# Hybrid layer: pooled mixing, selected-key paged attention and product-key experts

A Trainium2 kernel in raw Bass, and a series of changes to it. Each change is traced through the code, then its result is given.

The kernel normalizes prompt and sample tokens, projects them, rotates queries and keys, attends over keys chosen by an index score (cached pages for the samples), and adds a layer of product-key experts. Each engine runs its own instruction stream, and named semaphores are all that orders one stream against another. The gpsimd queue loads the gains, page table and the constants of `early_loads`, and the sync and scalar queues load most of the rest. The tensor engine multiplies into PSUM banks, which the vector and scalar engines empty into SBUF. The experts run in phases of 32 steps: for each step of nine tokens the vector and gpsimd engines build one-hot weights in two alternating slots, `spread` turns them into PSUM sums, and `collect` reduces these into `g_phase`.

## The inputs

The reference program's inputs, by name, type and shape:

~~~text
x_prompt: float32 [1, 256, 1024]
x_sample: float32 [8, 4, 1024]
cache_k: float32 [1, 80, 128, 128]
cache_v: float32 [1, 80, 128, 128]
cache_ik: float32 [1, 80, 128, 64]
state_pool: float32 [1, 8, 15, 512]
page_table: int32 [8, 8]
norm1_g: float32 [1, 1024]
w_in: float32 [1, 1024, 1864]
q_norm_g: float32 [1, 128]
k_norm_g: float32 [1, 128]
w_pool: float32 [1, 4, 128, 128]
pool_scale: float32 [1, 512]
w_o: float32 [1, 1024, 1024]
norm2_g: float32 [1, 1024]
w_pq: float32 [1, 1024, 2048]
sub_keys: float32 [1, 8, 2, 128, 128]
expert_u: float32 [1, 16384, 1024]
expert_v: float32 [1, 16384, 1024]
~~~

## The kernel

This version passes the check below. Parts that the changes do not touch are left out, as marked.

~~~python
from contextlib import ExitStack
import numpy as np
import concourse.bass as bass
from concourse import mybir
ALU = mybir.AluOpType
ACT = mybir.ActivationFunctionType
AX = mybir.AxisListType.X
F32 = mybir.dt.float32
F32R = mybir.dt.float32r
BF16 = mybir.dt.bfloat16
I32 = mybir.dt.int32
U32 = mybir.dt.uint32
P = 128
BANK = 512
EPS = 1e-6
THETA = 10000.0
NEG = -1e30
TAKEN = -3e38
WINDOWS = (2, 4, 8, 16)
def shape_constants(SEQ, DB, DS, PAST, NH, HD, IH, ID, NST):
    NT = SEQ + DB * DS
    pos = np.concatenate([np.arange(SEQ), np.tile(PAST + np.arange(DS), DB)]).astype(np.float32)
# ... lines 23 to 29 left out
    NW = len(WINDOWS)
# ... lines 31 to 57 left out
    iota = np.tile(np.arange(P, dtype=np.float32)[None], (P, 1))
    return dict(c_rope=rope, c_band=band, c_band_state=band_state, c_band_new=band_new, c_causal=causal,
                c_causal_new=causal_new, c_fold=fold, c_own=own, c_ident=np.eye(P, dtype=np.float32), c_iota=iota)
class Named(dict):
    def __init__(self, nc, ctx):
        self.nc, self.ctx = nc, ctx
    def __missing__(self, name):
        self[name] = self.ctx.enter_context(self.nc.semaphore(name))
        return self[name]
def hybrid_kernel(nc, x_prompt, x_sample, cache_k, cache_v, cache_ik, state_pool, page_table,
# ... lines 68 to 72 left out
    SEQ, D = x_prompt.shape[1:]
    DB, DS = x_sample.shape[:2]
    HD, ID = cache_k.shape[3], cache_ik.shape[3]
    PAGE = cache_k.shape[2]
    NPOOL = cache_k.shape[1]
    NPG = page_table.shape[1]
    PAST = NPG * PAGE
    NST, PW = state_pool.shape[2:]
    NG = w_pool.shape[1]
    NH = (D - PW) // HD
    RH = sub_keys.shape[1]
    NK = sub_keys.shape[3]
    IN_W = w_in.shape[2]
    IH = (IN_W - PW - NH * HD - 2 * HD - ID) // (ID + 1)
    TK = 16
    KC = D // P
    NS = DB * DS
    NT = SEQ + NS
    TILES = ((0, P), (P, P), (SEQ, NS))
    KEYS = PAST + DS
    KSEL_P = min(256, SEQ // 4)
    KSEL_S = min(256, KEYS // 4)
    SC = float(HD) ** -0.5
    RSLOTS = 2 * RH
    O_Q, O_K = PW, PW + NH * HD
    O_V = O_K + HD
    O_IQ = O_V + HD
    O_IK = O_IQ + IH * ID
    O_IW = O_IK + ID
# ... lines 102 to 104 left out
    psum = ctx.enter_context(nc.psum_tensor("psum", [P, 8, BANK], F32))
    base = (nc.sbuf_base + 63) // 64 * 64
    WORDS = (nc.sbuf_usable_end // 4) - base // 4 - 8
    high = [0]
    def at(name, off, shape, dt=F32):
        n = int(np.prod(shape[1:])) * (2 if dt == BF16 else 4)
        assert off * 4 + n <= WORDS * 4, (name, off, n, WORDS)
        high[0] = max(high[0], off * 4 + n)
        return nc.alloc_sbuf_tensor_at(name, shape, dt, offset=base + off * 4)
    cur = [0]
    def take(name, shape, dt=F32):
        n = (int(np.prod(shape[1:])) * (2 if dt == BF16 else 4) + 31) // 32 * 8
        t = at(name, cur[0], shape, dt)
        cur[0] += n
        return t
# ... lines 120 to 124 left out
    NU, PH = NK, 32
    NB = NT // PH
# ... lines 127 to 202 left out
    pnew = take("pnew", [P, 2, NS])
    pnewT = take("pnewT", [NS, 2, P])
    rstd_a = take("rstd_a", [P, NT])
    rstd_b = take("rstd_b", [P, NT])
    pages = take("pages", [1, DB * NPG], I32)
    iw = take("iw", [P, 3, IH])
    fold16 = at("fold16", A4 + 13 * P, [NS, 2, P], BF16)
    bias_s = at("bias_s", A4 + 4 * P, [NS, KEYS], BF16)
    band_state = take("band_state", [DB * NST, NG, NS])
    sr = at("sr", Z0, [P, 2, RSLOTS, NK])
    assert Z0 + 2 * RSLOTS * NK <= A0
    cur[0] = W1
    hit = take("hit", [P, TK, RH * TK], BF16)
    picked = take("picked", [P, TK, RH * TK], BF16)
    half_sum = take("half_sum", [P, TK // 2, RH * TK], BF16)
# ... lines 218 to 233 left out
    ROUTE_END = cur[0]
# ... lines 235 to 253 left out
    MAIN_END = cur[0]
# ... lines 255 to 258 left out
    S = Named(nc, ctx)
    u_in = [ctx.enter_context(nc.semaphore(f"u_in{i}")) for i in range(2)]
    v_tile_in = [ctx.enter_context(nc.semaphore(f"v_tile_in{i}")) for i in range(4)]
    def bc(ap, axis, n):
        a = ap.unsqueeze(axis)
        shape = list(a.shape)
        shape[axis] = n
        return a.to_broadcast(shape)
    QUADS = PH // 4
    EXP_AT = 8
    SLOTS_AT = PH // 2
    u_rows = expert_u.rearrange("a (n p) d -> (a n) p d", p=P)
    v_rows = expert_v.rearrange("a (n p) d -> (a n) p d", p=P)
    gain_loads = [
        (pages[0:1, :], page_table.rearrange("b n -> (b n)").unsqueeze(0)),
        (gain_rows[0:KC, :], norm1_g.rearrange("a (k p) -> (a k) p", p=P)),
        (gain_rows[KC:2 * KC, :], norm2_g.rearrange("a (k p) -> (a k) p", p=P)),
        (gain_rows[2 * KC:2 * KC + NG, :], pool_scale.rearrange("a (k p) -> (a k) p", p=P)),
        (head_gain[0:1, 0, :], q_norm_g), (head_gain[0:1, 1, :], k_norm_g),
    ]
    early_loads = [
        (rope[0:NS, 2, :], c_rope[SEQ:NT, :]), (rope[:, 0:2, :], c_rope[0:SEQ, :].rearrange("(t p) c -> p t c", p=P)),
        (fold[:], c_fold), (causal_new[:], c_causal_new), (own[:], c_own), (iota[:], c_iota),
    ]
    late_loads = [
        (band[:, 0], c_band[0:P]), (band[:, 1], c_band[P:SEQ]), (band_state[:], c_band_state),
        (band_new[:], c_band_new), (w_pool_sb[:], w_pool[0].rearrange("g c n -> c g n")),
# ... lines 286 to 288 left out
    ZQ = IN_W // 4
    ORDER = (2, 0, 1)
    def page_loads(eng, first, cache, dst, width, sem, pages_n):
        with eng.Fori(0, pages_n // 4) as i:
            pg = [eng.value_load(pages[0:1, bass.ds(4 * i + (first + u), 1)], min_val=0, max_val=NPOOL - 1)
                  for u in range(4)]
            for u in range(4):
                eng.dma_start(dst[:, bass.ds((4 * i + (first + u)) * width, width)],
                              cache[0, bass.ds(pg[u], 1), :, :].rearrange("a p d -> (a p) d")).then_inc(sem, 16)
    def ik_loads(eng, g, half):
        page_loads(eng, (4 * g + 2 * half) * NPG, cache_ik, ik_cache[:].rearrange("p b n d -> p (b n d)"), ID,
                   S[f"ik_in{g}"], 2 * NPG)
    def phases(eng, quad):
        last = NU // PH - 1
        for ph in range(last + 1):
            q0, q1 = ph * QUADS, (ph + 1) * QUADS
            if ph == 0:
                quad(q0, ph, start=True)
                q0 += 1
            if ph in (0, last):
                q1 -= 1
            with eng.Fori(q0, q1) as q:
                quad(q, ph)
            if ph in (0, last):
                quad(q1, ph, stop=True)
    def rs_copy(act, copy, q4):
        act.wait_ge(S["rs_psum"], 4 * q4 + 4)
        for t in range(2):
            a = copy(sr[:, t, 4 * q4:4 * q4 + 4, :].rearrange("p a b -> p (a b)"), psum[:, 4 + t, :])
        if q4 == 3:
            a = copy(sr_s[:].rearrange("p a b -> p (a b)"), psum[:, 6, :])
        a.then_inc(S["rs_copied"], 1)
    with nc.Block() as block:
        @block.sync
        def _(sp):
            sp.dma_start(ident[:], c_ident).then_inc(S["ident_in"], 16)
            for t, (t0, n) in enumerate(TILES):
                src = x_prompt[0, t0:t0 + n, :] if t < 2 else x_sample.rearrange("b s d -> (b s) d")
                sp.dma_start(x_nat[0:n, t, :], src).then_inc(S["x_in"], 16)
            sp.wait_ge(S["gains_in"], 16 * len(gain_loads))
            for k in range(KC):
                sp.dma_start(w_in_sb[:, k, :], w_in[0, k * P:(k + 1) * P, :]).then_inc(S[f"w_in_in{k}"], 16)
            sp.wait_ge(S["xT_psum"], KC)
            for g in range(2):
                ik_loads(sp, g, 0)
            page_loads(sp, 0, cache_k, k_cache[:].rearrange("p b n d -> p (b n d)"), HD, S["k_in"], DB * NPG)
            sp.dma_start(pool_sample[0, :, 0:NST - DS, :], state_pool[0, :, DS:NST, :]).then_inc(S["out_done"], 16)
            sp.wait_ge(S["rope_done"], 3)
            sp.wait_ge(S["idx_rope_done"], 3)
            for outs, col, w in ((( k_prompt, k_sample), O_K, HD), ((v_prompt, v_sample), O_V, HD),
                                 ((ik_prompt, ik_sample), O_IK, ID)):
                for t, (t0, n) in enumerate(TILES):
                    dst = outs[0][0, 0, t0:t0 + n, :] if t < 2 else outs[1][0].rearrange("b s d -> (b s) d")
                    sp.dma_start(dst, z[0:n, t, col:col + w]).then_inc(S["rows_out"], 16)
            sp.dma_start(pool_prompt[0, 0], z[P - NST:P, 1, 0:PW]).then_inc(S["rows_out"], 16)
            for b in range(DB):
# ... lines 345 to 357 left out
            def load_u(row, slot):
                sp.dma_start(u_raw[:, slot, :], u_rows[bass.ds(row, 1)].rearrange("a p d -> (a p) d")
                             ).then_inc(u_in[slot], 16)
            def load_v(row, slot):
                sp.dma_start(v_raw[:, slot, :], v_rows[bass.ds(row, 1)].rearrange("a p d -> (a p) d")
                             ).then_inc(v_tile_in[slot], 16)
# ... lines 364 to 374 left out
            def quad(q, ph, start=False, stop=False):
                end = stop and ph > 0
                for s in range(4):
                    if ph > 0 and not (end and s >= 2):
                        sp.wait_ge(S["tr_done"], 4 * q + (s + 1))
                        load_u(4 * q + (s + 2), s % 2)
                    if not end:
                        sp.wait_ge(S["v_lo_ready"], 4 * q + (s + 1))
                        load_v(4 * q + (s + 4), s)
            phases(sp, quad)
            sp.wait_ge(S["yn_copied"], 3)
            for t, (t0, n) in enumerate(TILES):
                dst = y_prompt[0, t0:t0 + n, :] if t < 2 else y_sample.rearrange("b s d -> (b s) d")
                sp.dma_start(dst, y_nat[0:n, t, :]).then_inc(S["out_done"], 16)
            sp.wait_ge(S["out_done"], 16 * 4)
        @block.tensor
        def _(pe):
            def tr(out, in_):
                n = in_.shape[0]
                return pe.transpose(out, in_, ident[0:n, 0:n])
# ... lines 395 to 401 left out
                mm.then_inc(S["xT_psum"], 1)
            pe.wait_ge(S["ones_set"], 1)
            for c in range(KC):
                pe.wait_ge(S["sq_ready"], c + 1)
                mm = pe.matmul(psum[:, 4, 0:NT], ones[:, :], sq[:, c, :], start=(c == 0), stop=(c == KC - 1))
            mm.then_inc(S["ssq_done"], 1)
            pe.wait_ge(S["gains_in"], 16 * len(gain_loads))
            tr(psum[:, 5, 0:2 * KC + NG], gain_rows[:, :])
            pe.matmul(psum[:, 6, 0:2 * HD], ones[0:1, :], head_gain[0:1, :, :].rearrange("p a b -> p (a b)"),
                      start=True, stop=True).then_inc(S["gains_psum"], 1)
            for k in range(KC):
                pe.wait_ge(S["hT_ready"], k + 1)
                pe.wait_ge(S[f"w_in_in{k}"], 16)
                for j in range(4):
                    mm = pe.matmul(psum[32 * j:32 * j + 32, 0, 0:ZQ], hT[:, k, SEQ:NT],
                                   w_in_sb[:, k, ZQ * j:ZQ * (j + 1)], start=(k == 0), stop=(k == KC - 1),
                                   tile_position=(0, 32 * j), skip_group_check=True)
            mm.then_inc(S["z_done"], 1)
            for t in range(2):
                if t:
                    pe.wait_ge(S["z_copied"], 1)
                for k in range(KC):
                    for j in range(4):
                        w = min(BANK, IN_W - BANK * j)
                        mm = pe.matmul(psum[:, 4 - 4 * t + j, 0:w], hT[:, k, t * P:(t + 1) * P],
                                       w_in_sb[:, k, BANK * j:BANK * j + w], start=(k == 0), stop=(k == KC - 1))
                mm.then_inc(S["z_done"], 1)
            def step_idx(b):
                if b % 4 == 0:
                    pe.wait_ge(S[f"ik_in{b // 4}"], 16 * 4 * NPG)
                if b >= 2:
                    pe.wait_ge(S["ikT_odd" if b % 2 else "ikT_even"], b // 2)
                for n in range(NPG):
                    mm = tr(psum[0:ID, 4 + 2 * (b % 2) + n // 4, (n % 4) * P:(n % 4 + 1) * P], ik_cache[:, b, n, :])
                mm.then_inc(S["ikT_psum"], 1)
            def scores_s(g, q, keys, new, bank0):
                for lo, w, bank in ((0, BANK, 0), (BANK, BANK, 1), (PAST, DS, 2)):
                    for j in range(4):
                        k = new(4 * g + j) if lo == PAST else keys(j)[:, lo:lo + w]
                        mm = pe.matmul(psum[32 * j:32 * j + 32, bank0 + bank, 0:w],
                                       q[:, 4 * g + j].rearrange("p h s -> p (h s)"), k, start=True, stop=True,
                                       skip_group_check=True, tile_position=(0, 32 * j))
                return mm
            pe.wait_ge(S["z_copied"], 2)
            step_idx(0)
            step_idx(1)
            t, n = 2, NS
            pe.wait_ge(S["rope_done"], 1)
            pe.wait_ge(S["idx_rope_done"], 1)
            pe.wait_ge(S["z_copied"], 3)
            for h in range(NH):
                tr(psum[:, 3, h * n:(h + 1) * n], z[0:n, t, O_Q + h * HD:O_Q + (h + 1) * HD])
# ... lines 454 to 493 left out
            for t in range(2):
# ... lines 495 to 499 left out
                mm.then_inc(S["idx_psum"], 1)
            pe.wait_ge(S["late_in"], 16 * len(late_loads))
            for g in range(NG):
                cols = slice(g * P, (g + 1) * P)
# ... lines 504 to 557 left out
            for c in range(KC):
# ... lines 559 to 562 left out
                                   start=(k == 0), stop=(k == KC - 1))
                mm.then_inc(S["wo_psum"], 1)
            pe.wait_ge(S["bias_s_ready"], 1)
            pe.wait_ge(S["x1_prompt"], KC)
            for g in range(2):
                for lo, w, bank in ((0, BANK, 2 * g), (BANK, BANK, 2 * g + 1), (PAST, DS, 6 + g)):
                    mm = pe.matmul(psum[:, bank, 0:w], fold16[:, g, :], bias_s[:, lo:lo + w], start=True, stop=True)
                mm.then_inc(S["spread_psum"], 1)
            for g in range(2):
                pe.wait_ge(S["pnew_ready"], g + 1)
                if g:
                    pe.wait_ge(S["sT_copied"], 1)
                for n in range(NPG):
# ... lines 576 to 642 left out
            def transpose_u(slot, count):
                pe.wait_ge(u_in[slot], 16 * count)
                for c in range(KC):
                    mm = tr(psum[:, 4 + c // 4, (c % 4) * P:(c % 4 + 1) * P], u_raw[:, slot, c * P:(c + 1) * P])
                mm.then_inc(S["tr_done"], 1)
# ... lines 648 to 656 left out
                                       start=(i == 0), stop=(i == 3 * KC - 1))
                        i += 1
                mm.then_inc(S["a_done"], 1)
            def spread(slot, n, bank0, i_step=None):
                pe.wait_ge(S["j_ready"], n + 1)
                if i_step is None:
                    pe.wait_ge(S["i_ready"], n + (1 - PH))
                else:
                    pe.wait_ge(S["i_ready_odd" if slot else "i_ready"], i_step + 1)
                for b in range(NB):
                    mm = pe.matmul(psum[:, bank0 + b // 5, (b % 5) * 96:(b % 5) * 96 + 96], j_hot[:, slot, :, b],
                                   i_hot[:, slot, :, :, b], start=True, stop=True, skip_group_check=True)
                mm.then_inc(S["g_psum"], 1)
            def spread_first(s, n, m):
                pe.wait_ge(S["g_copied"], n)
                spread(s, n, 6, m)
            def ahead(m, start=False, weights=False):
                for s in range(2):
                    pe.wait_ge(S["uT_raw_ready"], 4 * m + (2 * s + 2))
                    transpose_u((s + 1) % 2, m + (1 + s))
                    pair = 2 * m + (s - SLOTS_AT)
                    if weights:
                        spread_first(0, 2 * pair, pair)
                    prod_u(s, 2 * m + s, start)
                    if weights:
                        spread_first(1, 2 * pair + 1, pair)
# ... lines 683 to 700 left out
            def prod_v(s, n, start):
                pe.wait_ge(S["ag_lo_ready"], n - s % 2)
                for i in range(4):
                    c = 4 * (s % 2) + i
                    if not (start and s % 2 == 0 and i < 2):
                        pe.wait_ge(S["y_added"], 4 * n + (i - 9))
                    k = 0
                    for slot in ((s + 2) // 2 * 2 % 4, (s + 2) // 2 * 2 % 4 + 1):
                        for a, b in ((v_hi, ag_hi), (v_hi, ag_lo), (v_lo, ag_hi)):
                            mm = pe.matmul(psum[:, i % 2, 0:NT], a[:, slot, c * P:(c + 1) * P], b[:, slot, :],
                                           start=(k == 0), stop=(k == 5))
                            k += 1
                    mm.then_inc(S["y_psum"], 1)
            def quad(q, ph, start=False, stop=False):
                spreads = ph < NU // PH - 1
                end = stop and ph > 0
                for s in range(4):
                    n = 4 * q + s
                    if ph > 0:
# ... lines 720 to 722 left out
                            transpose_u((s + 1) % 2, 2 * q + 1 + (s + 1) // 2)
                        prod_u(s, n)
                    elif not (start and s < 2):
                        prod_v(s, n, start and s == 2)
                    if spreads:
                        pe.wait_ge(S["g_copied"], n + PH)
                        spread(s % 2, n + PH, 6, None if ph else 2 * q + (s // 2 + PH // 2))
                    if ph > 0:
                        prod_v(s, n, False)
            phases(pe, quad)
            for s in range(2):
                prod_v(s, NU + s, False)
            pe.wait_ge(S["y_added"], 4 * NU)
# ... lines 736 to 742 left out
        def _(act):
            def copy(out, in_):
                return act.activation(out, in_, ACT.Copy)
# ... lines 746 to 753 left out
            act.wait_ge(S["rstd_half"], 1)
            act.activation(rstd_a[:, :], rstd_b[:, :], ACT.Sqrt).then_inc(S["rstd_root"], 1)
            def head_root(i, n):
                act.wait_ge(S["head_var"], i + 1)
                act.activation(small[0:n, 16:16 + NH + 1], small[0:n, 8:8 + NH + 1], ACT.Sqrt
                               ).then_inc(S["head_root"], 1)
            act.wait_ge(S["gains_in"], 16 * len(gain_loads))
            act.wait_ge(S["xT_psum"], KC)
            for g in range(2):
                ik_loads(act, g, 1)
            def copy_z(t):
                act.wait_ge(S["z_done"], t + 2)
                for j in range(4):
                    w = min(BANK, IN_W - BANK * j)
                    a = copy(z[:, t, BANK * j:BANK * j + w], psum[:, 4 - 4 * t + j, 0:w])
                a.then_inc(S["z_copied"], 1)
            def copy_ikT(b):
                act.wait_ge(S["ikT_psum"], b + 1)
                copy(ikT[:, b, :], psum[0:ID, 4:6, :].rearrange("p a b -> p (a b)")).then_inc(S["ikT_even"], 1)
            head_root(0, NS)
            act.wait_ge(S["z_copied"], 1)
            copy_z(0)
            head_root(1, P)
            copy_z(1)
            copy_ikT(0)
            act.wait_ge(S["heads_psum"], 1)
            copy(qkT[:, NH, SEQ:NT], psum[:, 3, NH * NS:(NH + 1) * NS])
# ... lines 781 to 789 left out
            for dst, src in late_loads:
                act.dma_start(dst, src).then_inc(S["late_in"], 16)
            for g in range(2):
                act.wait_ge(S["idx_g_done"], g + 1)
# ... lines 794 to 801 left out
            copy(score_s[:, 0:PAST], psum[0:NS, 0:2, :].rearrange("p a b -> p (a b)"))
            copy(score_s[:, PAST:KEYS], psum[0:NS, 2, 0:DS]).then_inc(S["score_s_copied"], 1)
            head_root(2, P)
            for t in range(2):
# ... lines 806 to 825 left out
            for b in range(DB):
# ... lines 827 to 832 left out
                if b % 4 == 3:
                    g = b // 4
                    act.wait_ge(S["log_g_done"], g + 1)
                    copy(log_s[:, g, 0:PAST], psum[:, 0:2, :].rearrange("p a b -> p (a b)"))
                    copy(log_s[:, g, PAST:KEYS], psum[:, 2, 0:DS]).then_inc(S["log_s_copied"], 1)
            for r in range(4):
                act.wait_ge(S["keysT_psum"], r + 1)
# ... lines 840 to 859 left out
            for g in range(2):
                act.wait_ge(S["s_max"], g + 1)
                act.activation(log_s[:, g, :], log_s[:, g, :], ACT.Exp, bias=small[:, 42 + g:43 + g], scale=SC,
                               accum_out=small[:, 44 + g:45 + g]).then_inc(S["s_exp"], 1)
            for g in range(2):
                act.wait_ge(S["sT_psum"], g + 1)
# ... lines 866 to 893 left out
            rs_copy(act, copy, 3)
            def split_u(slot, n, free=True, start=False):
                act.wait_ge(S["tr_done"], n + 1)
                if free:
                    act.wait_ge(S["a_done"], n - 1)
                for half in range(2):
# ... lines 900 to 905 left out
                    if half:
                        a.then_inc(S["uT_hi_ready"], 1)
            def high_u(slot, n, free=True):
                act.wait_ge(S["tr_done"], n + 1)
                if free:
                    act.wait_ge(S["a_done"], n - 1)
                copy(uT_hi[:, slot % 2].rearrange("p a b -> p (a b)"), psum[:, 4:6, :].rearrange("p a b -> p (a b)")
                     ).then_inc(S["uT_hi_ready"], 1)
            def ahead(m, start=False):
                for s in range(2):
                    n = 2 * m + s
                    split_u(s + 1, n + 1, not (start and s == 0))
                    act.wait_ge(S["a_done"], n + 1)
                    act.activation(g_odd[:, bass.ds(n, 1)].rearrange("p k a b -> p (k a b)"),
                                   psum[:, 2 + s, 0:NT], ACT.Gelu).then_inc(S["act_ready"], 1)
# ... lines 921 to 925 left out
            for t in range(3):
                H = RH if t < 2 else 2
# ... lines 928 to 945 left out
            def quad(q, ph, start=False, stop=False):
                for s in range(4):
# ... lines 948 to 954 left out
                    if ph > 0:
                        act.wait_ge(S["a_done"], n + 1)
                        act.wait_ge(S["prod_ready"], n - 1)
                        act.activation(act_g[:, s % 2, :], psum[:, 2 + s % 2, 0:NT], ACT.Gelu
                                       ).then_inc(S["act_ready"], 1)
                    act.wait_ge(S["prod_ready"], n + 1)
                    copy(ag_hi[:, s, :], ag[:, s % 2, :]).then_inc(S["ag_hi_ready"], 1)
            phases(act, quad)
# ... lines 963 to 966 left out
        def _(pool):
            steps = [0]
            def settle(ins):
                steps[0] += 1
                ins.then_inc(S["pool_step"], 1)
                pool.wait_ge(S["pool_step"], steps[0])
            pool.memset(ones[:, :], 1.0).then_inc(S["ones_set"], 1)
            for dst, src in gain_loads:
                pool.dma_start(dst, src).then_inc(S["gains_in"], 16)
            for dst, src in early_loads:
                pool.dma_start(dst, src).then_inc(S["consts_in"], 16)
            pool.wait_ge(S["consts_in"], 16 * len(early_loads))
            for i, t in enumerate(ORDER):
                n = TILES[t][1]
                pool.wait_ge(S["z_copied"], i + 1)
                if i:
                    pool.wait_ge(S["idx_rope_done"], i)
# ... lines 984 to 1006 left out
            def low_u(slot, n):
                for half in range(2):
                    chunks = slice(4 * half, 4 * half + 4)
                    pool.wait_ge(S["uT_raw_ready"], 2 * n + (half + 1))
                    p = pool.tensor_tensor(uT_lo[:, slot % 2, chunks], uT_raw[:, chunks],
                                           uT_hi[:, slot % 2, chunks].bitcast(F32), ALU.subtract)
                p.then_inc(S["uT_lo_ready"], 1)
            def odd_weights(pair, token):
                pool.wait_ge(S["i_eq_odd"], pair + 1)
                pool.tensor_tensor(i_hot[:, 1], bc(i_eq[:, 1], 1, 3), bc(w3[:, :, bass.ds(token, NB)], 2, PH),
                                   ALU.mult).then_inc(S["i_ready_odd"], 1)
# ... lines 1018 to 1023 left out
            low_u(1, SLOTS_AT + 1)
            pool.wait_ge(S["g_psum"], 2)
            odd_weights(1, 3 * NB)
            low_u(0, SLOTS_AT + 2)
            with pool.Fori(SLOTS_AT // 2 + 1, PH // 2) as m:
                for s in range(2):
                    pair = 2 * m + (s - SLOTS_AT)
                    pool.wait_ge(S["g_psum"], 2 * pair)
                    odd_weights(pair, 2 * NB * pair + NB)
                    low_u(s + 1, 2 * m + (s + 1))
            def quad(q, ph, start=False, stop=False):
                for s in range(4):
                    n = 4 * q + s
                    pool.wait_ge(S["v_hi_ready"], n + 1)
                    pool.tensor_tensor(v_lo[:, s, :], v_raw[:, s, :], v_hi[:, s, :].bitcast(F32),
                                       ALU.subtract).then_inc(S["v_lo_ready"], 1)
                    pool.wait_ge(S["ag_hi_ready"], n + 1)
                    pool.tensor_tensor(ag_lo[:, s, :], ag[:, s % 2, :], ag_hi[:, s, :].bitcast(F32),
                                       ALU.subtract).then_inc(S["ag_lo_ready"], 1)
                    if ph == 0 and s % 2 == 0:
                        pool.wait_ge(S["g_psum"], n + PH)
                        odd_weights(2 * q + (s // 2 + PH // 2), NB * n + NB)
            phases(pool, quad)
        @block.vector
        def _(dve):
            steps = [0]
            def settle(ins):
                steps[0] += 1
                ins.then_inc(S["dve_step"], 1)
                dve.wait_ge(S["dve_step"], steps[0])
            def inverse_mean(out, in_, n, half):
                settle(dve.tensor_scalar(out, in_, 1.0 / n, EPS, ALU.mult, ALU.add))
                dve.reciprocal(out, out).then_inc(half, 1)
            dve.wait_ge(S["ssq_done"], 1)
            inverse_mean(rstd_b[:, :], psum[:, 4, 0:NT], D, S["rstd_half"])
            dve.wait_ge(S["rstd_root"], 1)
            dve.wait_ge(S["gains_copied"], 1)
            for c in range(KC):
                dve.scalar_tensor_tensor(hT[:, c, :], xT[:, c, :], gains[:, c:c + 1], rstd_a[:, :], ALU.mult,
                                         ALU.mult).then_inc(S["hT_ready"], 1)
            def rope_qk(i):
                dve.wait_ge(S["consts_in"], 16 * len(early_loads))
                t = ORDER[i]
                n = TILES[t][1]
                dve.wait_ge(S["z_copied"], i + 1)
                x = z[0:n, t, O_Q:O_V].rearrange("p (h d) -> p h d", d=HD)
                settle(dve.tensor_tensor(head_sq[0:n], x, x, ALU.mult))
                settle(dve.tensor_reduce(small[0:n, 0:NH + 1], head_sq[0:n], AX, ALU.add))
                inverse_mean(small[0:n, 8:8 + NH + 1], small[0:n, 0:NH + 1], HD, S["head_var"])
                dve.wait_ge(S["head_root"], i + 1)
                settle(dve.tensor_tensor(x, x, bc(small[0:n, 16:16 + NH + 1], 2, HD), ALU.mult))
                settle(dve.tensor_tensor(x, x, gain5[0:n], ALU.mult))
                x = z[0:n, t, O_Q:O_V].rearrange("p (h a d) -> p h a d", a=2, d=HD // 2)
                cos, sin = (bc(rope[0:n, t, o:o + HD // 2], 1, NH + 1) for o in (0, HD // 2))
                tmp = [rope_tmp[0:n, i, :].rearrange("p (h d) -> p h d", h=NH + 1) for i in range(4)]
                dve.tensor_tensor(tmp[0], x[:, :, 0], cos, ALU.mult)
                dve.tensor_tensor(tmp[1], x[:, :, 1], sin, ALU.mult)
                dve.tensor_tensor(tmp[2], x[:, :, 1], cos, ALU.mult)
                settle(dve.tensor_tensor(tmp[3], x[:, :, 0], sin, ALU.mult))
                dve.tensor_tensor(x[:, :, 0], tmp[0], tmp[1], ALU.subtract)
                dve.tensor_tensor(x[:, :, 1], tmp[2], tmp[3], ALU.add).then_inc(S["rope_done"], 1)
            def take_top(score, work, rounds):
                best = top8[0:score.shape[0], :]
                for r in rounds:
                    left = score if r == 0 else work
                    settle(dve.max(best, left))
                    settle(dve.match_replace(work, best, left, TAKEN))
            dve.wait_ge(S["z_done"], 1)
            for j in range(4):
                ins = dve.tensor_copy(z[0:NS, 2, ZQ * j:ZQ * (j + 1)], psum[32 * j:32 * j + 32, 0, 0:ZQ])
            ins.then_inc(S["z_copied"], 1)
            rope_qk(0)
            rope_qk(1)
            for b in range(1, DB, 2):
                dve.wait_ge(S["ikT_psum"], b + 1)
                dve.tensor_copy(ikT[:, b, :], psum[0:ID, 6:8, :].rearrange("p a b -> p (a b)")
                                ).then_inc(S["ikT_odd"], 1)
            rope_qk(2)
            def select_p(t):
# ... lines 1103 to 1105 left out
                for h in range(1, IH):
                    ins = dve.scalar_tensor_tensor(score_p[:, :], rel_p[:, h, :], iw[:, t, h:h + 1], score_p[:, :],
                                                   ALU.mult, ALU.add)
                    if h < IH - 1:
                        settle(ins)
                ins.then_inc(S["idx_summed"], 1)
                dve.wait_ge(S["idx_summed"], t + 1)
                dve.wait_ge(S["late_in"], 16 * len(late_loads))
                settle(dve.tensor_tensor(score_p[:, :], score_p[:, :], causal[:, t, :], ALU.add))
                take_top(score_p[:, :], work_p[:, :], range(KSEL_P // 8))
# ... lines 1116 to 1118 left out
            def max_p(t):
                dve.wait_ge(S["log_p_psum"], t + 1)
                settle(dve.tensor_reduce(small[:, 24:28],
                                         psum[:, 2 - 2 * t:4 - 2 * t, :].rearrange("p a (h k) -> p (a h) k", h=2),
                                         AX, ALU.max))
                dve.tensor_scalar(small[:, 28:32], small[:, 24:28], -SC, None, ALU.mult).then_inc(S["p_max"], 1)
            def norm_p(t):
                dve.wait_ge(S["p_exp"], t + 1)
                settle(dve.reciprocal(small[:, 36:40], small[:, 32:36]))
                dve.tensor_tensor(prob_p[:], prob_p[:], bc(small[:, 36:40], 2, SEQ), ALU.mult
                                  ).then_inc(S["p_norm"], 1)
            def add_wo(c):
                dve.wait_ge(S["wo_psum"], c + 1)
                dve.tensor_tensor(xT[:, c, 0:SEQ], xT[:, c, 0:SEQ], psum[:, c % 4, 0:SEQ], ALU.add
                                  ).then_inc(S["x1_prompt"], 1)
# ... lines 1134 to 1138 left out
            for r in range(KSEL_S // 8):
                if r in between:
                    step, which = between[r]
                    step(which)
                take_top(score_s[:, :], work_s[:, :], [r])
            settle(dve.tensor_tensor(work_s[:, :], work_s[:, :], score_s[:, :], ALU.is_equal))
            dve.tensor_copy(fold16[:], fold[:])
            dve.tensor_scalar(bias_s[:, 0:PAST], work_s[:, 0:PAST], NEG, None, ALU.mult)
            dve.scalar_tensor_tensor(bias_s[:, PAST:KEYS], work_s[:, PAST:KEYS], NEG, causal_new[:, :], ALU.mult,
                                     ALU.add).then_inc(S["bias_s_ready"], 1)
            for g in range(2):
                dve.wait_ge(S["spread_psum"], g + 1)
                dve.tensor_tensor(log_s[:, g, 0:PAST], log_s[:, g, 0:PAST],
                                  psum[:, 2 * g:2 * g + 2, :].rearrange("p a b -> p (a b)"), ALU.add)
                settle(dve.tensor_tensor(log_s[:, g, PAST:KEYS], log_s[:, g, PAST:KEYS], psum[:, 6 + g, 0:DS],
                                         ALU.add))
                settle(dve.tensor_reduce(small[:, 40 + g:41 + g], log_s[:, g, :], AX, ALU.max))
                dve.tensor_scalar(small[:, 42 + g:43 + g], small[:, 40 + g:41 + g], -SC, None, ALU.mult
                                  ).then_inc(S["s_max"], 1)
            for g in range(2):
# ... lines 1159 to 1161 left out
                dve.tensor_tensor(pnew[:, g, :].rearrange("p (b s) -> p b s", b=DB), bc(own[:, g, :], 2, DS),
                                  bc(log_s[:, g, PAST:KEYS], 1, DB), ALU.mult).then_inc(S["pnew_ready"], 1)
            dve.wait_ge(S["wo_sT_psum"], 1)
            x_s = xT[:, :, SEQ:NT].rearrange("p (j a) t -> p j a t", a=2)
            for a in range(2):
                ins = dve.tensor_tensor(x_s[:, :, a], x_s[:, :, a],
                                        psum[:, 5, a * P:(a + 1) * P].rearrange("p (j t) -> p j t", j=4), ALU.add)
            ins.then_inc(S["x1_ready"], 1)
            dve.wait_ge(S["ssq2_done"], 1)
            inverse_mean(rstd_b[:, :], psum[:, 4, 0:NT], D, S["rstd2_half"])
# ... lines 1172 to 1212 left out
            for t in range(3):
                H = RH if t < 2 else 2
                ins = dve.tensor_tensor(slots[:, t, 2, 0:H], fv[:, t, 0:H], fv[:, t, 0:H, 0:1].to_broadcast([P, H, TK]),
                                        ALU.subtract)
                ins.then_inc(S["rexp_in"], 1)
                dve.tensor_copy(sib[:, t, 0:2 * H], si[:, t, 0:2 * H])
            def look_up(t, c):
                H = RH if t < 2 else 2
# ... lines 1221 to 1231 left out
            for t in range(3):
                H = RH if t < 2 else 2
# ... lines 1234 to 1253 left out
            dve.wait_ge(S["h_split_lo"], 1)
            def find_i(slot, token, ph, ready=S["i_eq_ready"]):
                dve.tensor_tensor(i_eq[:, slot], counts[:, ph * PH:(ph + 1) * PH, :],
                                  bc(iT[:, bass.ds(token, NB)], 1, PH), ALU.is_equal).then_inc(ready, 1)
            def find_j(slot, token):
                dve.tensor_tensor(j_hot[:, slot], counts[:], bc(jT[:, bass.ds(token, NB)], 1, P),
                                  ALU.is_equal).then_inc(S["j_ready"], 1)
            def put_weights(slot, n, token):
                dve.wait_ge(S["i_eq_ready"], n + 1)
                dve.tensor_tensor(i_hot[:, slot], bc(i_eq[:, slot], 1, 3), bc(w3[:, :, bass.ds(token, NB)], 2, PH),
                                  ALU.mult).then_inc(S["i_ready"], 1)
            flat_ps = psum[:].rearrange("p a b -> p (a b)")
            def collect(n, bank0, ph, step):
                dve.wait_ge(S["g_psum"], n + 1)
                dve.tensor_copy(small[0:1, 62:63], iota[0:1, 0:1])
                for b0, nb in ((0, 5), (5, 4)):
                    lo = (bank0 + b0 // 5) * BANK
                    parts = flat_ps[:, lo:lo + nb * 96].rearrange("p (b a i) -> p b i a", b=nb, a=3)
                    out = g_phase[ph % 2][:, bass.ds(step, 1), :, b0:b0 + nb].rearrange("p k i b -> p (k b) i")
                    ins = dve.tensor_reduce(out, parts, AX, ALU.add)
                ins.then_inc(S["g_copied"], 1)
            def even_hits(pair, token):
                find_i(0, token, 0)
                find_j(0, token)
                put_weights(0, pair, token)
            def pair_of_steps(pair, token, start=False):
                if not start:
                    collect(2 * pair - 1, 6, 0, 2 * pair - 1)
                find_j(1, token + NB)
                dve.wait_ge(S["i_ready_odd"], pair + 1)
                find_i(1, token + 3 * NB, 0, S["i_eq_odd"])
                collect(2 * pair, 6, 0, 2 * pair)
                even_hits(pair + 1, token + 2 * NB)
# ... lines 1287 to 1299 left out
            def low_u(slot, n):
                dve.wait_ge(S["uT_hi_ready"], n + 1)
                dve.tensor_tensor(uT_lo[:, slot % 2].rearrange("p a b -> p (a b)"), flat_ps[:, 4 * BANK:6 * BANK],
                                  uT_hi[:, slot % 2].rearrange("p a b -> p (a b)").bitcast(F32), ALU.subtract
                                  ).then_inc(S["uT_lo_ready"], 1)
            def add_y(s, n, i):
                c = 4 * (s % 2) + i
                dve.wait_ge(S["y_psum"], 4 * n + (i - 7))
                dve.tensor_tensor(xT[:, c, :], xT[:, c, :], psum[:, i % 2, 0:NT], ALU.add
                                  ).then_inc(S["y_added"], 1)
            def quad(q, ph, start=False, stop=False):
                spreads = ph < NU // PH - 1
                for s in range(4):
                    n = 4 * q + s
                    in_ph = n - ph * PH
                    if spreads and ph > 0:
                        dve.wait_ge(S["g_psum"], n + PH - 1)
                        find_i(s % 2, NB * in_ph, ph + 1)
                        find_j(s % 2, NB * in_ph)
                        put_weights(s % 2, n, NB * in_ph)
                    if ph > 0:
                        if not (stop and s == 3):
                            low_u(s + 1, n + 1)
                        dve.wait_ge(S["act_ready"], n + 1)
                        gelu = act_g[:, s % 2, :]
                    else:
                        gelu = g_odd[:, bass.ds(n, 1)].rearrange("p k a b -> p (k a b)")
                    if not (start and s < 2):
                        dve.wait_ge(S["ag_lo_ready"], n - 1)
                    dve.wait_ge(S["g_copied"], n + PH if spreads else NU)
                    dve.tensor_tensor(ag[:, s % 2, :].rearrange("p (k b) -> p k b", b=NB),
                                      gelu.rearrange("p (k b) -> p k b", b=NB),
                                      g_phase[ph % 2][:, :, bass.ds(in_ph, 1), :].rearrange("p k a b -> p k (a b)"),
                                      ALU.mult).then_inc(S["prod_ready"], 1)
                    if ph > 0:
                        for i in range(4):
                            add_y(s, n, i)
                    else:
                        add = (lambda i: None) if start and s < 2 else (lambda i: add_y(s, n, i))
                        token = NB * n + NB
                        hit = not (stop and s == 3)
                        add(0)
                        if hit:
                            find_i((s + 1) % 2, token, 1, S["i_eq_ready" if s % 2 else "i_eq_odd"])
                        add(1)
                        if hit:
                            find_j((s + 1) % 2, token)
                        add(2)
                        if hit and s % 2:
                            put_weights(0, 2 * q + ((s + 1) // 2 + PH // 2), token)
                        dve.wait_ge(S["prod_ready"], n + 1)
                        dve.tensor_copy(small[0:1, 61:62], iota[0:1, 0:1])
                        add(3)
                    if spreads:
                        collect(n + PH, 6, ph + 1, in_ph)
            phases(dve, quad)
            for s in range(2):
                for i in range(4):
                    add_y(s, NU + s, i)
    ctx.close()
_INS = ["x_prompt", "x_sample", "cache_k", "cache_v", "cache_ik", "state_pool", "page_table", "norm1_g", "w_in",
        "q_norm_g", "k_norm_g", "w_pool", "pool_scale", "w_o", "norm2_g", "w_pq", "sub_keys", "expert_u", "expert_v"]
def kernel(**inputs):
# ... lines 1363 to 1366 left out
    _, SEQ, D = a["x_prompt"].shape
    DB, DS, _ = a["x_sample"].shape
    HD, ID = a["cache_k"].shape[3], a["cache_ik"].shape[3]
    NST, PW = a["state_pool"].shape[2:]
    IH = (a["w_in"].shape[2] - PW - (D - PW) - 2 * HD - ID) // (ID + 1)
    PAST = a["page_table"].shape[1] * a["cache_k"].shape[2]
# ... lines 1373 to 1377 left out
    args = {n: nc.dram_tensor(n, v.shape, mybir.dt.from_np(v.dtype), kind="ExternalInput").ap() for n, v in a.items()}
    for n, shape in outs:
        args[n] = nc.dram_tensor(n, shape, F32, kind="ExternalOutput").ap()
# ... lines 1381 to 1384 left out
~~~

## The check

Each version is built for the chip and then run in the instruction-level simulator with its race detector on. The run must end, and the outputs must be finite and agree with the reference within bounds. A version can fail by a data race (a PSUM bank conflict among them), a semaphore race, a deadlock, NaN or inf, wrong values, a read of memory that it has not written, or a refusal by the build. The simulator fills memory that was never written with NaN and refuses most reads of bytes that still belong to an earlier tile.

## Change 1, to the kernel above

~~~diff
--- before.py
+++ after.py
@@ -405,7 +405,7 @@
                 pe.wait_ge(S["sq_ready"], c + 1)
                 mm = pe.matmul(psum[:, 4, 0:NT], ones[:, :], sq[:, c, :], start=(c == 0), stop=(c == KC - 1))
             mm.then_inc(S["ssq_done"], 1)
-            pe.wait_ge(S["gains_in"], 16 * len(gain_loads))
+            pe.wait_ge(S["consts_in"], 16 * len(early_loads))
             tr(psum[:, 5, 0:2 * KC + NG], gain_rows[:, :])
             pe.matmul(psum[:, 6, 0:2 * HD], ones[0:1, :], head_gain[0:1, :, :].rearrange("p a b -> p (a b)"),
                       start=True, stop=True).then_inc(S["gains_psum"], 1)
@@ -566,7 +566,7 @@
             pe.wait_ge(S["x1_prompt"], KC)
             for g in range(2):
                 for lo, w, bank in ((0, BANK, 2 * g), (BANK, BANK, 2 * g + 1), (PAST, DS, 6 + g)):
-                    mm = pe.matmul(psum[:, bank, 0:w], fold16[:, g, :], bias_s[:, lo:lo + w], start=True, stop=True)
+                    mm = pe.matmul(psum[:, bank, 0:w], fold[:, g, :], score_s[:, lo:lo + w], start=True, stop=True)
                 mm.then_inc(S["spread_psum"], 1)
             for g in range(2):
                 pe.wait_ge(S["pnew_ready"], g + 1)
~~~

The change makes the tensor engine wait on `consts_in` instead of `gains_in` before it reads `gain_rows` and `head_gain`, and feeds the spread matmuls from `fold` and `score_s` instead of `fold16` and `bias_s`. Two things are to be checked: whether `score_s` holds the mask bias when those matmuls read it, and whether the `consts_in` wait guarantees that `gain_rows` and `head_gain` have landed.

The scalar engine fills `score_s` with index scores through `copy(score_s[:, 0:PAST], ...)` and `copy(score_s[:, PAST:KEYS], ...)`. `take_top` then runs KSEL_S // 8 = 32 rounds, whose `match_replace` writes `work_s` and leaves `score_s` alone. The following `ALU.is_equal` needs the scores intact and puts 1 in `work_s` at every key not taken. NEG times that goes to `bias_s`, whose last write raises `bias_s_ready`. Past that wait `score_s` therefore still holds scores, and the products with NEG sit only in `bias_s`, which the matmuls no longer read.

The gpsimd queue issues six `gain_loads`, then six `early_loads`. The Trainium skill, "DMA: Bandwidth & Descriptors", says that for such DMAs all 16 engines post a strongly ordered +1, landing after that engine's earlier writes. At 96 on `consts_in`, `gain_rows`, `head_gain` and `fold` have landed, so this wait holds.

The vector engine adds the spread scores to `log_s`. Keys are no longer excluded from the sample softmax for being unselected, so `y_sample` comes out wrong, while prompt attention selects through `score_p`.

Verdict: it gives wrong values.

Result: the version gave wrong values.

~~~text
output 0 (1, 256, 1024): relative error 5.485e-06 (under 2e-2 is asked for); farthest at (0, 18, 458): -1.339255690574646 for -1.339332103729248
output 1 (8, 4, 1024): relative error 6.170e-01 (under 2e-2 is asked for); farthest at (2, 1, 944): 0.9938646554946899 for -4.761090278625488
output 2 (1, 1, 256, 128): relative error 2.016e-06 (under 2e-2 is asked for); farthest at (0, 0, 216, 2): 0.2099786400794983 for 0.2100238800048828
output 3 (1, 1, 256, 128): relative error 2.433e-06 (under 2e-2 is asked for); farthest at (0, 0, 255, 60): 3.354857921600342 for 3.3548355102539062
output 4 (1, 1, 256, 64): relative error 2.980e-06 (under 2e-2 is asked for); farthest at (0, 0, 199, 33): -1.7604783773422241 for -1.7604330778121948
[cut]
~~~

## Change 2, to the kernel above

~~~diff
--- before.py
+++ after.py
@@ -206,8 +206,6 @@
     rstd_b = take("rstd_b", [P, NT])
     pages = take("pages", [1, DB * NPG], I32)
     iw = take("iw", [P, 3, IH])
-    fold16 = at("fold16", A4 + 13 * P, [NS, 2, P], BF16)
-    bias_s = at("bias_s", A4 + 4 * P, [NS, KEYS], BF16)
     band_state = take("band_state", [DB * NST, NG, NS])
     sr = at("sr", Z0, [P, 2, RSLOTS, NK])
     assert Z0 + 2 * RSLOTS * NK <= A0
@@ -325,9 +323,9 @@
             for t, (t0, n) in enumerate(TILES):
                 src = x_prompt[0, t0:t0 + n, :] if t < 2 else x_sample.rearrange("b s d -> (b s) d")
                 sp.dma_start(x_nat[0:n, t, :], src).then_inc(S["x_in"], 16)
-            sp.wait_ge(S["gains_in"], 16 * len(gain_loads))
             for k in range(KC):
                 sp.dma_start(w_in_sb[:, k, :], w_in[0, k * P:(k + 1) * P, :]).then_inc(S[f"w_in_in{k}"], 16)
+            sp.wait_ge(S["consts_in"], 16 * len(early_loads))
             sp.wait_ge(S["xT_psum"], KC)
             for g in range(2):
                 ik_loads(sp, g, 0)
@@ -405,7 +403,7 @@
                 pe.wait_ge(S["sq_ready"], c + 1)
                 mm = pe.matmul(psum[:, 4, 0:NT], ones[:, :], sq[:, c, :], start=(c == 0), stop=(c == KC - 1))
             mm.then_inc(S["ssq_done"], 1)
-            pe.wait_ge(S["gains_in"], 16 * len(gain_loads))
+            pe.wait_ge(S["consts_in"], 16 * len(early_loads))
             tr(psum[:, 5, 0:2 * KC + NG], gain_rows[:, :])
             pe.matmul(psum[:, 6, 0:2 * HD], ones[0:1, :], head_gain[0:1, :, :].rearrange("p a b -> p (a b)"),
                       start=True, stop=True).then_inc(S["gains_psum"], 1)
@@ -566,7 +564,7 @@
             pe.wait_ge(S["x1_prompt"], KC)
             for g in range(2):
                 for lo, w, bank in ((0, BANK, 2 * g), (BANK, BANK, 2 * g + 1), (PAST, DS, 6 + g)):
-                    mm = pe.matmul(psum[:, bank, 0:w], fold16[:, g, :], bias_s[:, lo:lo + w], start=True, stop=True)
+                    mm = pe.matmul(psum[:, bank, 0:w], fold[:, g, :], score_s[:, lo:lo + w], start=True, stop=True)
                 mm.then_inc(S["spread_psum"], 1)
             for g in range(2):
                 pe.wait_ge(S["pnew_ready"], g + 1)
@@ -761,6 +759,10 @@
             act.wait_ge(S["xT_psum"], KC)
             for g in range(2):
                 ik_loads(act, g, 1)
+            act.wait_ge(S["z_done"], 1)
+            for j in range(4):
+                a = copy(z[0:NS, 2, ZQ * j:ZQ * (j + 1)], psum[32 * j:32 * j + 32, 0, 0:ZQ])
+            a.then_inc(S["z_copied"], 1)
             def copy_z(t):
                 act.wait_ge(S["z_done"], t + 2)
                 for j in range(4):
@@ -771,7 +773,6 @@
                 act.wait_ge(S["ikT_psum"], b + 1)
                 copy(ikT[:, b, :], psum[0:ID, 4:6, :].rearrange("p a b -> p (a b)")).then_inc(S["ikT_even"], 1)
             head_root(0, NS)
-            act.wait_ge(S["z_copied"], 1)
             copy_z(0)
             head_root(1, P)
             copy_z(1)
@@ -1088,10 +1089,6 @@
                     left = score if r == 0 else work
                     settle(dve.max(best, left))
                     settle(dve.match_replace(work, best, left, TAKEN))
-            dve.wait_ge(S["z_done"], 1)
-            for j in range(4):
-                ins = dve.tensor_copy(z[0:NS, 2, ZQ * j:ZQ * (j + 1)], psum[32 * j:32 * j + 32, 0, 0:ZQ])
-            ins.then_inc(S["z_copied"], 1)
             rope_qk(0)
             rope_qk(1)
             for b in range(1, DB, 2):
@@ -1142,10 +1139,9 @@
                     step(which)
                 take_top(score_s[:, :], work_s[:, :], [r])
             settle(dve.tensor_tensor(work_s[:, :], work_s[:, :], score_s[:, :], ALU.is_equal))
-            dve.tensor_copy(fold16[:], fold[:])
-            dve.tensor_scalar(bias_s[:, 0:PAST], work_s[:, 0:PAST], NEG, None, ALU.mult)
-            dve.scalar_tensor_tensor(bias_s[:, PAST:KEYS], work_s[:, PAST:KEYS], NEG, causal_new[:, :], ALU.mult,
-                                     ALU.add).then_inc(S["bias_s_ready"], 1)
+            settle(dve.tensor_scalar(score_s[:, :], work_s[:, :], NEG, None, ALU.mult))
+            dve.tensor_tensor(score_s[:, PAST:KEYS], score_s[:, PAST:KEYS], causal_new[:, :], ALU.add
+                              ).then_inc(S["bias_s_ready"], 1)
             for g in range(2):
                 dve.wait_ge(S["spread_psum"], g + 1)
                 dve.tensor_tensor(log_s[:, g, 0:PAST], log_s[:, g, 0:PAST],
~~~

The change drops `fold16` and `bias_s` and builds the bias in `score_s`, moves the first `z` copy to the scalar engine, and replaces two `gains_in` waits with `consts_in`. Two things are to be checked: whether `pages`, `gain_rows` and `head_gain` have landed once `consts_in` reaches its count, and whether `score_s` holds the finished bias from `bias_s_ready` until the spread matmuls read it.

The gpsimd queue issues six `gain_loads`, with `pages`, `gain_rows` and `head_gain`, then six `early_loads`. `consts_in` reaches 16 * 6 = 96 only when all six later loads have given their 16. By the Trainium skill, "DMA: Bandwidth & Descriptors", a DMA from this queue gets its +1 from all 16 engines, each strongly ordered behind that engine's earlier writes. The gain loads precede on every engine, so 96 covers all three buffers.

`settle` completes the `is_equal`, the last read of the scores, before `tensor_scalar` overwrites `score_s` with NEG times `work_s`. That write is settled too, and only then does the add of `causal_new` run and raise `bias_s_ready`. The tensor engine waits for that 1, and the vector engine's next step waits for `spread_psum`. The bias is complete and stays in place; `fold` is covered by the `consts_in` wait.

The moved copy closes no circle: the scalar engine raises `z_copied` to 1 ahead of `head_root(0, NS)`, and `rope_qk(0)` needs that 1 to raise `head_var`.

Verdict: it passes the check.

Result: the version passed the check.

## Change 3, on top of change 2

~~~diff
--- before.py
+++ after.py
@@ -267,14 +267,12 @@
     SLOTS_AT = PH // 2
     u_rows = expert_u.rearrange("a (n p) d -> (a n) p d", p=P)
     v_rows = expert_v.rearrange("a (n p) d -> (a n) p d", p=P)
-    gain_loads = [
+    early_loads = [
         (pages[0:1, :], page_table.rearrange("b n -> (b n)").unsqueeze(0)),
         (gain_rows[0:KC, :], norm1_g.rearrange("a (k p) -> (a k) p", p=P)),
         (gain_rows[KC:2 * KC, :], norm2_g.rearrange("a (k p) -> (a k) p", p=P)),
         (gain_rows[2 * KC:2 * KC + NG, :], pool_scale.rearrange("a (k p) -> (a k) p", p=P)),
         (head_gain[0:1, 0, :], q_norm_g), (head_gain[0:1, 1, :], k_norm_g),
-    ]
-    early_loads = [
         (rope[0:NS, 2, :], c_rope[SEQ:NT, :]), (rope[:, 0:2, :], c_rope[0:SEQ, :].rearrange("(t p) c -> p t c", p=P)),
         (fold[:], c_fold), (causal_new[:], c_causal_new), (own[:], c_own), (iota[:], c_iota),
     ]
@@ -658,7 +656,7 @@
             def spread(slot, n, bank0, i_step=None):
                 pe.wait_ge(S["j_ready"], n + 1)
                 if i_step is None:
-                    pe.wait_ge(S["i_ready"], n + (1 - PH))
+                    pe.wait_ge(S["i_ready"], n + (1 - PH // 2))
                 else:
                     pe.wait_ge(S["i_ready_odd" if slot else "i_ready"], i_step + 1)
                 for b in range(NB):
@@ -724,7 +722,7 @@
                         prod_v(s, n, start and s == 2)
                     if spreads:
                         pe.wait_ge(S["g_copied"], n + PH)
-                        spread(s % 2, n + PH, 6, None if ph else 2 * q + (s // 2 + PH // 2))
+                        spread(s % 2, n + PH, 6)
                     if ph > 0:
                         prod_v(s, n, False)
             phases(pe, quad)
@@ -755,7 +753,7 @@
                 act.wait_ge(S["head_var"], i + 1)
                 act.activation(small[0:n, 16:16 + NH + 1], small[0:n, 8:8 + NH + 1], ACT.Sqrt
                                ).then_inc(S["head_root"], 1)
-            act.wait_ge(S["gains_in"], 16 * len(gain_loads))
+            act.wait_ge(S["consts_in"], 16 * len(early_loads))
             act.wait_ge(S["xT_psum"], KC)
             for g in range(2):
                 ik_loads(act, g, 1)
@@ -972,8 +970,6 @@
                 ins.then_inc(S["pool_step"], 1)
                 pool.wait_ge(S["pool_step"], steps[0])
             pool.memset(ones[:, :], 1.0).then_inc(S["ones_set"], 1)
-            for dst, src in gain_loads:
-                pool.dma_start(dst, src).then_inc(S["gains_in"], 16)
             for dst, src in early_loads:
                 pool.dma_start(dst, src).then_inc(S["consts_in"], 16)
             pool.wait_ge(S["consts_in"], 16 * len(early_loads))
@@ -1041,9 +1037,6 @@
                     pool.wait_ge(S["ag_hi_ready"], n + 1)
                     pool.tensor_tensor(ag_lo[:, s, :], ag[:, s % 2, :], ag_hi[:, s, :].bitcast(F32),
                                        ALU.subtract).then_inc(S["ag_lo_ready"], 1)
-                    if ph == 0 and s % 2 == 0:
-                        pool.wait_ge(S["g_psum"], n + PH)
-                        odd_weights(2 * q + (s // 2 + PH // 2), NB * n + NB)
             phases(pool, quad)
         @block.vector
         def _(dve):
@@ -1063,7 +1056,6 @@
                 dve.scalar_tensor_tensor(hT[:, c, :], xT[:, c, :], gains[:, c:c + 1], rstd_a[:, :], ALU.mult,
                                          ALU.mult).then_inc(S["hT_ready"], 1)
             def rope_qk(i):
-                dve.wait_ge(S["consts_in"], 16 * len(early_loads))
                 t = ORDER[i]
                 n = TILES[t][1]
                 dve.wait_ge(S["z_copied"], i + 1)
@@ -1312,7 +1304,7 @@
                         dve.wait_ge(S["g_psum"], n + PH - 1)
                         find_i(s % 2, NB * in_ph, ph + 1)
                         find_j(s % 2, NB * in_ph)
-                        put_weights(s % 2, n, NB * in_ph)
+                        put_weights(s % 2, n + PH // 2, NB * in_ph)
                     if ph > 0:
                         if not (stop and s == 3):
                             low_u(s + 1, n + 1)
@@ -1336,15 +1328,13 @@
                         hit = not (stop and s == 3)
                         add(0)
                         if hit:
-                            find_i((s + 1) % 2, token, 1, S["i_eq_ready" if s % 2 else "i_eq_odd"])
+                            find_i((s + 1) % 2, token, 1)
                         add(1)
                         if hit:
                             find_j((s + 1) % 2, token)
                         add(2)
-                        if hit and s % 2:
-                            put_weights(0, 2 * q + ((s + 1) // 2 + PH // 2), token)
-                        dve.wait_ge(S["prod_ready"], n + 1)
-                        dve.tensor_copy(small[0:1, 61:62], iota[0:1, 0:1])
+                        if hit:
+                            put_weights((s + 1) % 2, n + (PH // 2 + 1), token)
                         add(3)
                     if spreads:
                         collect(n + PH, 6, ph + 1, in_ph)
~~~

The change merges `gain_loads` into `early_loads`, drops the `consts_in` wait in `rope_qk`, and moves phase 0's `odd_weights` in `quad` to `put_weights` on the vector engine. Two things are to be checked: whether the `i_ready` and `i_eq_ready` counts match the weights each `spread` reads in every phase, and whether `z_copied` orders the loads of `early_loads` before `rope_qk` reads them.

In the version it starts from, phase 0's first `spread`, step 32, has `i_step` 16 and waits for 17 on `i_ready` with no put in the loop before it. Even pairs 0 to 16 thus supply 17 on `i_eq_ready` and `i_ready`. Now step n's `find_i` makes `i_eq_ready` n + 18, exactly what `put_weights` with n + 17 asks for, and `i_ready` becomes n + 18. Step n + 33 needs (n + 33) - 15 = n + 18.

Phase 0 puts for n = 0 to 30 and ends at 48. At n = 32 the put waits for 49, the count after its own `find_i`, and step 64 needs 49. Step 127 needs 112, which n = 95 gives. Slot 1 is free at n = 0, since `g_copied` at 32 stands behind `g_psum` at 32.

Twelve loads give 192 on `consts_in`. The scalar engine waits for 192 before its copies raise `z_copied` to 1, and `rope_qk(0)` waits for that 1. `rope` and its fellow constants have landed.

Verdict: it passes the check.

Result: the version passed the check.

## Change 4, on top of change 2

~~~diff
--- before.py
+++ after.py
@@ -325,7 +325,7 @@
                 sp.dma_start(x_nat[0:n, t, :], src).then_inc(S["x_in"], 16)
             for k in range(KC):
                 sp.dma_start(w_in_sb[:, k, :], w_in[0, k * P:(k + 1) * P, :]).then_inc(S[f"w_in_in{k}"], 16)
-            sp.wait_ge(S["consts_in"], 16 * len(early_loads))
+            sp.wait_ge(S["gains_in"], 16 * len(gain_loads))
             sp.wait_ge(S["xT_psum"], KC)
             for g in range(2):
                 ik_loads(sp, g, 0)
@@ -403,7 +403,7 @@
                 pe.wait_ge(S["sq_ready"], c + 1)
                 mm = pe.matmul(psum[:, 4, 0:NT], ones[:, :], sq[:, c, :], start=(c == 0), stop=(c == KC - 1))
             mm.then_inc(S["ssq_done"], 1)
-            pe.wait_ge(S["consts_in"], 16 * len(early_loads))
+            pe.wait_ge(S["gains_in"], 16 * len(gain_loads))
             tr(psum[:, 5, 0:2 * KC + NG], gain_rows[:, :])
             pe.matmul(psum[:, 6, 0:2 * HD], ones[0:1, :], head_gain[0:1, :, :].rearrange("p a b -> p (a b)"),
                       start=True, stop=True).then_inc(S["gains_psum"], 1)
~~~

The change makes the sync engine, before `ik_loads`, and the tensor engine, before its transpose of `gain_rows`, wait on the full `gains_in` count instead of `consts_in`. Two things are to be checked: whether the load of `fold` is ordered before the spread matmuls by the waits that remain, and whether `gains_in` covers `pages`, `gain_rows` and `head_gain` wherever these two engines read them.

`fold` is one of the six `early_loads`, which together bring `consts_in` to 96. The tensor engine no longer waits on that semaphore, but before the spread matmuls it waits for `bias_s_ready` at 1. The vector engine raises it with the add of `causal_new`, after `rope_qk(0)`, `rope_qk(1)` and `rope_qk(2)` in its own stream. Each of these begins with `dve.wait_ge(S["consts_in"], 16 * len(early_loads))`. So 96 on `consts_in` comes before `bias_s_ready`, and `fold` has landed when the matmuls read it.

The gpsimd queue still issues `gain_loads`: one load for `pages`, three for `gain_rows` and two for `head_gain`. Each adds 16 to `gains_in`, so 96 is reached only when all six are complete, and both restored waits ask for 16 * 6 = 96. On the sync engine the wait stands before `ik_loads(sp, g, 0)` and the later `page_loads`, which read `pages`. On the tensor engine it stands before `tr(psum[:, 5, 0:2 * KC + NG], gain_rows[:, :])` and the `head_gain` matmul. Every one of these reads follows its load.

Verdict: it passes the check.

Result: the version passed the check.
